# A change to a kernel

A Trainium2 kernel in Tile for eight cores. Each change is traced through the code before it is run; then its result is given, and at the end why.

## The inputs

From the reference program:

~~~python
D_MODEL = 1024
BATCH = 1
SEQ = 1024
DEPTH = 2
CTX_LEN = 256
GRID_W = 64
BLOCK = 128
WINDOW = 128
ROPE_BASE = 10000.0
EPS = 1e-6
NEG_INF = -1e30
H_A = 8
HKV_A = 2
G_A = H_A // HKV_A
HD_A = 64
SCALE_A = HD_A ** -0.5
H_B = 8
Q_LORA = 384
KV_LORA = 256
NOPE_B = 64
ROPE_B = 32
V_B = 64
SCALE_B = (NOPE_B + ROPE_B) ** -0.5
W_C = 512
CONV_K = 3
W_BRANCH = 512
IN_SIZES = (H_A * HD_A, HKV_A * HD_A, HKV_A * HD_A, W_BRANCH,
            Q_LORA, KV_LORA, ROPE_B, W_BRANCH,
            W_C, W_C, W_C, W_BRANCH,
            D_MODEL, D_MODEL, D_MODEL)
D_IN = sum(IN_SIZES)
kernel_name = "hybrid_gated_branch_diffusion_trunk"
_drawn_inputs = setup_float32
def setup_float32(seed: int = 0) -> dict:
    key = jax.random.key(0)
    ks = jax.random.split(key, 17)
    f32 = jnp.float32
    def nrm(k, shape, scale):
        return jax.random.normal(k, shape, f32) * scale
    return {
        "x": nrm(ks[0], (BATCH, SEQ, D_MODEL), 1.0),
        "c": nrm(ks[1], (BATCH, D_MODEL), 1.0),
        "ctx": nrm(ks[2], (BATCH, CTX_LEN, D_MODEL), 1.0),
        "c_ctx": nrm(ks[3], (D_MODEL,), 1.0),
        "w_mod": nrm(ks[4], (DEPTH, D_MODEL, 3 * D_MODEL), 0.5 * D_MODEL ** -0.5),
        "b_mod": nrm(ks[5], (DEPTH, 3 * D_MODEL), 0.01),
        "g_pre": 1.0 + nrm(ks[6], (DEPTH, D_MODEL), 0.05),
        "g_post": 1.0 + nrm(ks[7], (DEPTH, D_MODEL), 0.05),
        "w_in": nrm(ks[8], (DEPTH, D_MODEL, D_IN), D_MODEL ** -0.5),
        "sink": nrm(ks[9], (DEPTH, H_A), 1.0),
        "g_qa": 1.0 + nrm(ks[10], (DEPTH, Q_LORA), 0.05),
        "w_qb": nrm(ks[11], (DEPTH, Q_LORA, H_B * (NOPE_B + ROPE_B)), Q_LORA ** -0.5),
        "g_kva": 1.0 + nrm(ks[12], (DEPTH, KV_LORA), 0.05),
        "w_kvb": nrm(ks[13], (DEPTH, KV_LORA, H_B * (NOPE_B + V_B)), KV_LORA ** -0.5),
        "conv_w": nrm(ks[14], (DEPTH, CONV_K, W_C), CONV_K ** -0.5),
        "w_branch": nrm(ks[15], (DEPTH, 3, W_BRANCH, D_MODEL), W_BRANCH ** -0.5),
        "w_o": nrm(ks[16], (DEPTH, D_MODEL, D_MODEL), D_MODEL ** -0.5),
    }
def setup_float32(seed=0):
    import zlib
    import numpy as np
    out = dict(_drawn_inputs(seed))
    spreads = {}
    factors = {'b_mod': 3.01, 'g_post': 2.71, 'sink': 8.0, 'g_qa': 8.0, 'g_kva': 8.0}
    for name, (base, spread) in spreads.items():
        noise = np.random.default_rng([zlib.crc32(name.encode()), seed]).standard_normal(out[name].shape)
        drawn = base * np.exp(spread * noise) if base else spread * noise
        out[name] = jnp.asarray(drawn.astype(out[name].dtype))
    for name, factor in factors.items():
        out[name] = (out[name] * factor).astype(out[name].dtype)
    return out
def setup_inputs():
    return {k: jnp.asarray(v).astype(jnp.bfloat16) for k, v in setup_float32(0).items()}
~~~

## The kernel

This version passes the check below. Parts that the changes do not touch are left out, as marked.

~~~python
import numpy as np
import ml_dtypes
import concourse.bass as bass
from concourse import mybir
from concourse.kernels.custom_comms.mesh import tile_mesh_allgather_device, tile_mesh_alltoall_device
F16 = mybir.dt.float16
BF = mybir.dt.bfloat16
F32 = mybir.dt.float32
ALU = mybir.AluOpType
ACTF = mybir.ActivationFunctionType
AX = mybir.AxisListType.X
GROUPS = [list(range(8))]
EPS = 1e-6
TK = 160
NW = 8
O_LK = 0
O_QL = 320
O_KR = 800
# ... lines 19 to 27 left out
def _tables():
# ... lines 29 to 40 left out
    tab = np.zeros((8, 128, 416), np.float32)
# ... lines 42 to 44 left out
    for r in range(8):
        t = slice(r * 128, (r + 1) * 128)
        tab[r, :, 0:128] = np.tile(ca[:, t], (4, 1))
        tab[r, :, 128:256] = np.tile(sa[:, t], (4, 1))
# ... lines 49 to 79 left out
def kernel(tc, ins, outs):
    nc = tc.nc
    V, A, P, T = nc.vector, nc.scalar, nc.gpsimd, nc.tensor
# ... lines 83 to 101 left out
    with es:
        cp = es.enter_context(tc.tile_pool(name="const", bufs=1))
        wp = es.enter_context(tc.tile_pool(name="wring", bufs=NW))
        ap = es.enter_context(tc.tile_pool(name="act", bufs=1))
        sp = es.enter_context(tc.tile_pool(name="scr", bufs=2))
# ... lines 107 to 111 left out
        def mmt():
            return pmm.tile([128, 512], F32, name="mm", tag="mm")
# ... lines 114 to 119 left out
        epsb = {}
# ... lines 121 to 153 left out
        def wload(l, c0, n=512, gate=None):
# ... lines 155 to 175 left out
        def wload_small(l, W):
# ... lines 177 to 179 left out
            src = ins["w_qb"][l].rearrange("(k p) c -> p k c", p=128)
# ... lines 181 to 183 left out
        def wload_rest(l, W, gate_at, gate):
# ... lines 185 to 194 left out
            def wbload(i):
                t = wp.tile([128, 4, 1024], BF, name="w", tag="w")
                src = ins["w_branch"][l, i].rearrange("(k p) c -> p k c", p=128)
                for k in range(4):
                    dma(t[:, k:k + 1, :], src[:, k:k + 1, :])
# ... lines 200 to 202 left out
            src = ins["w_o"][l].rearrange("(k p) c -> p k c", p=128)
            for i in range(2):
                t = wtile()
                for k in (0, 2, 4, 6):
                    dma(t[:, k:k + 2, :], src[:, k:k + 2, i * 512:(i + 1) * 512])
                W["o"].append(t)
        tab = cp.tile([128, 416], F32, name="tab")
        nc.sync.dma_start(out=tab[:], in_=tab_d[bass.ds(pid_sp, 1), :, :].rearrange("o p f -> (o p) f"))
        Er = cp.tile([64, 128], F32, name="Er")
        nc.sync.dma_start(out=Er[:], in_=E_d[:, :])
        perm = cp.tile([128, 128], F16, name="perm")
        nc.sync.dma_start(out=perm[:], in_=perm_d[:, :])
        o1024 = cp.tile([128, 128], BF, name="o1024")
        V.memset(o1024[:], 1.0 / 1024)
        o256 = cp.tile([128, 128], BF, name="o256")
        V.memset(o256[:], 1.0 / 256)
# ... lines 219 to 221 left out
        pt = pT.tile([128, 512], BF, name="pt", tag="T")
# ... lines 223 to 225 left out
        A.activation(th[:], cT, ACTF.Tanh, scale=0.5)
        sc = ap.tile([128, 16], F32, name="sc")
        V.scalar_tensor_tensor(sc[:], th[:], 1.0, cT, ALU.add, ALU.mult)
        V.tensor_scalar(sc[:], sc[:], 0.5, None, ALU.mult)
        sc4 = ap.tile([128, 4, 8], F16, name="sc4")
        V.tensor_copy(out=sc4[:, 0:2, :], in_=sc[:].rearrange("p (c k) -> p c k", c=2))
        V.tensor_tensor(sc4[:, 2:4, :], sc[:].rearrange("p (c k) -> p c k", c=2), sc4[:, 0:2, :], ALU.subtract)
        mymod = sp.tile([4, 2, 384], F32, name="mymod", tag="u", bufs=1)
        allmod = [ap.tile([96, 128], F32, name="allmod%d" % i) for i in range(2)]
        state = {}
        def mod_part(l):
            ps = mmt()
# ... lines 238 to 241 left out
            tile_mesh_allgather_device(tc, allmod[l][:], mymod[:, l, :], "R c (j p) -> S (R c j) p", sizes={"j": 3},
                                       replica_groups=GROUPS, stream="mod%d" % l)
        class Gather:
            def __init__(self, out, src, stream, **pat):
                self.out, self.src, self.pat = out, src, pat
                self.cm = tc.collective(replica_groups=GROUPS, shared_outs=[out], sems=1, stream=stream)
                self.cc = self.cm.__enter__()
            def send(self):
                (recv,) = self.cc.sems
                inc = self.cc.remote_dma_broadcast_einops(self.out, self.src, remote_sem=recv, **self.pat)
# ... lines 252 to 256 left out
        xT = ap.tile([128, 8, TK], F32, name="xT")
        for (src, n, off) in ((xin, 128, 0), (cin, 32, 128)):
            pt = pT.tile([128, 8, n], BF, name="pt", tag="T")
            for k in range(8):
                T.transpose(pt[:, k, :], src[:, k * 128:(k + 1) * 128], idbf[0:n, 0:n])
            V.tensor_copy(out=xT[:, :, off:off + n], in_=pt[:])
        pt = pT.tile([128, 512], BF, name="pt", tag="T")
# ... lines 264 to 266 left out
        V.tensor_copy(out=vec[:], in_=pt[:, 0:90])
        cw = cp.tile([128, 2, 3, 4], F32, name="cw")
        V.tensor_copy(out=cw[:].rearrange("p a b c -> p (a b c)"), in_=pt[:, 128:152])
# ... lines 270 to 273 left out
        V.tensor_scalar(gqa[:], vec[:, 80:86], float(1.5 ** 0.5), None, ALU.mult)
        gkva = vec[:, 86:90]
        modc = cp.tile([128, 2, 24, 2], F32, name="modc")
        av = cp.tile([128, 2, 8, 2], F32, name="av")
        gg = cp.tile([128, 2, 8, 2], F32, name="gg")
        def mod_cols(l):
            ps = mmt()
            T.matmul(ps[:, 0:48], lhsT=allmod[l][:], rhs=sel[:], start=True, stop=True)
            V.tensor_tensor(modc[:, l, :, :], ps[:, 0:48].rearrange("p (g c) -> p g c", c=2),
                            bmod[:, l, :].unsqueeze(2).broadcast_to([128, 24, 2]), ALU.add)
            V.scalar_tensor_tensor(av[:, l], modc[:, l, 8:16, :], 1.0,
                                   gpre[:, l, :].unsqueeze(2).broadcast_to([128, 8, 2]), ALU.add, ALU.mult)
            V.tensor_tensor(gg[:, l], modc[:, l, 16:24, :],
                            gpost[:, l, :].unsqueeze(2).broadcast_to([128, 8, 2]), ALU.mult)
        def warm(n):
            ps = mmt()
            for _ in range(n):
                T.matmul(ps[:], lhsT=o1024[:], rhs=o1024[:, 0:1].broadcast_to([128, 512]), start=True, stop=True)
        def rms_stats(sq, nk, ones, eps, n):
            st = mmt()
            for k in range(nk):
                T.matmul(st[:, 0:n], lhsT=ones[:], rhs=sq[:, k, 0:n], start=(k == 0), stop=(k == nk - 1))
# ... lines 296 to 315 stand in the diff
            for k in (0, 4):
                A.activation(sq[:, k:k + 4, 0:n], xT[:, k:k + 4, a:b], ACTF.Square)
            return rms_stats(sq, 8, o1024, EPS, n)
        def parts(a, b):
            r = []
            if a < 128:
                r.append((0, a, min(b, 128)))
            if b > 128:
                r.append((1, max(a, 128), b))
            return r
        def h_gen(l, h, a, b, rs):
            n = b - a
            g = 2 if n > 64 else 4
            for k0 in range(0, 8, g):
                u = sp.tile([128, g, TK if g == 2 else 64], F32, name="xh", tag="mb")
                V.tensor_tensor(u[:, :, 0:n], xT[:, k0:k0 + g, a:b], rs[:, 0:n].unsqueeze(1).broadcast_to([128, g, n]), ALU.mult)
                for i in range(g):
                    k = k0 + i
                    for c, aa, bb in parts(a, b):
                        o, x_ = h[:, k, aa:bb], u[:, i, aa - a:bb - a]
                        if c == 0 and k % 2 == 1:
                            A.activation(o, x_, ACTF.Identity, bias=modc[:, l, k, c:c + 1], scale=av[:, l, k, c:c + 1])
                        else:
                            V.tensor_scalar(o, x_, av[:, l, k, c:c + 1], modc[:, l, k, c:c + 1], ALU.mult, ALU.add)
# ... lines 340 to 355 left out
        def lat_norm(l, mine, st):
            psA, psB, n, nq, a, b, bq = st
            sqa = sp.tile([128, 3, TK], BF, name="sqa", tag="sql")
            A.activation(sqa[:, 0:2, 0:n], psA[:, 0:2 * n].rearrange("p (i t) -> p i t", i=2), ACTF.Square)
            R = sp.tile([64, TK], F32, name="R", tag="R")
            V.tensor_tensor(R[:, 0:n], psA[0:64, 2 * n:3 * n], tab[0:64, 256 + a:256 + b], ALU.mult)
            rsa = rms_stats(sqa, 2, o256, EPS, n)
            if nq > 0:
                sqb = sp.tile([128, 3, TK], BF, name="sqb", tag="sql")
                A.activation(sqb[:, :, 0:nq], psB[:, 0:3 * nq].rearrange("p (i t) -> p i t", i=3), ACTF.Square)
                rsb = rms_stats(sqb, 3, o256, EPS * 1.5, nq)
            ps = mmt()
            T.matmul(ps[:, 0:n], lhsT=Er[:], rhs=R[:, 0:n], start=True, stop=True)
            A.copy(mine[64:128, O_KR + a:O_KR + b], ps[64:128, 0:n])
            for i in range(2):
                V.scalar_tensor_tensor(mine[:, O_LK + i * TK + a:O_LK + i * TK + b], psA[:, i * n:(i + 1) * n],
                                       gkva[:, 2 * l + i:2 * l + i + 1], rsa[:, 0:n], ALU.mult, ALU.mult)
            for i in range(3 if nq > 0 else 0):
                V.scalar_tensor_tensor(mine[:, O_QL + i * TK + a:O_QL + i * TK + bq], psB[:, i * nq:(i + 1) * nq],
                                       gqa[:, 3 * l + i:3 * l + i + 1], rsb[:, 0:nq], ALU.mult, ALU.mult)
        def akv_x(l, W, h, mine):
# ... lines 377 to 382 left out
            kA = sp.tile([128, 128], F16, name="kA", tag="kA", bufs=1)
            A.copy(kA[:], ps[:, 0:128])
            A.copy(mine[:, O_VA:O_VA + 128], ps[:, 128:256])
            t2 = sp.tile([128, 128], F32, name="t2", tag="t2", bufs=1)
            P.tensor_tensor(t2[:], kA[:], tab[:, 0:128], ALU.mult)
            mh = mine[:, O_H:O_H + 32].rearrange("p (k c) -> p k c", c=4)
            P.tensor_copy(out=mh[:, :, 0:2], in_=h[:, :, 0:128:127])
            return kA, t2
        def akv_c(l, W, h, mine):
            ps = mmt()
# ... lines 393 to 397 left out
            A.copy(mine[:, O_KA + 128:O_KA + 160], ps[:, 0:32])
            A.copy(mine[:, O_VAC:O_VAC + 32], ps[:, 32:64])
            mh = mine[:, O_H:O_H + 32].rearrange("p (k c) -> p k c", c=4)
            P.tensor_copy(out=mh[:, :, 2:4], in_=h[:, :, 128:160:31])
        def akv_rot(kA, t2, mine):
            ps = mmt()
            T.matmul(ps[:, 0:128], lhsT=perm[:], rhs=kA[:], start=True, stop=True)
            t1 = sp.tile([128, 128], F32, name="t1", tag="t1", bufs=1)
            V.tensor_tensor(t1[:], ps[:, 0:128], tab[:, 128:256], ALU.mult)
            return V.tensor_tensor(mine[:, O_KA:O_KA + 128], t1[:], t2[:], ALU.add).ins.name
        units = []
        debt = [0.0]
        def fill(us):
            debt[0] += us
            while units and debt[0] > 0.3 * units[0][0]:
                c, f = units.pop(0)
# ... lines 414 to 421 left out
        rs = h_stats(0, TK)
# ... lines 423 to 453 left out
        def layer(l, W, h, mine, Wn):
# ... lines 455 to 464 left out
                    def f(i=i, wt=wt, c=c):
                        o = i % per
                        if o == 0:
                            box["ps"] = mmt()
                        ps = box["ps"]
                        for k in range(8):
                            T.matmul(ps[:, o * n:(o + 1) * n], lhsT=wt[:, k, c:c + 128], rhs=rhs[:, k, 0:n],
                                     start=(k == 0), stop=(k == 7))
                        if o == per - 1 or i == len(wts) - 1:
                            evac(i - o, o + 1, ps[:, 0:(o + 1) * n].rearrange("p (i t) -> p i t", i=o + 1))
# ... lines 475 to 520 left out
            tga, tgb, tgc = at([128, 8, TK], "tga"), at([128, 8, TK], "tgb"), at([128, 8, TK], "tgc")
# ... lines 522 to 526 left out
            P.tensor_copy(out=latc[:], in_=rx[:, :, O_LK:O_LK + 2 * TK].rearrange("p r (k t) -> p k r t", k=2)[:, :, :, 128:160])
            A.copy(kx[64:128], rx[64:128, :, O_KR:O_KR + 128])
            lk = rx[:, :, O_LK:O_LK + 2 * TK].rearrange("p r (k t) -> p r k t", k=2)
            lq = rx[:, :, O_QL:O_QL + 3 * TK].rearrange("p r (k t) -> p r k t", k=3)
# ... lines 531 to 533 left out
            def kproj(r0, rn):
                ps = smt()
                for k in range(2):
                    T.matmul(ps[0:64, 0:rn * TK], lhsT=wkvb[:, k, 0:64], rhs=lk[:, r0:r0 + rn, k, :],
                             start=(k == 0), stop=(k == 1))
                pv = ps[0:64, 0:rn * TK].rearrange("p (r t) -> p r t", r=rn)
                A.copy(kx[0:64, r0:r0 + rn, :], pv[:, :, 0:128])
# ... lines 541 to 550 left out
            def vproj(v):
                ps = mmt()
# ... lines 553 to 556 left out
                A.copy(v[:, 0:8, :], ps[:].rearrange("p (t d) -> p t d", t=8))
                ps = mmt()
# ... lines 559 to 584 left out
            P.tensor_copy(out=hC[:, :, 0:1], in_=hl[:, 0, :, 1:2])
            P.tensor_copy(out=hC[:, :, 129:130], in_=hl[:, 2, :, 0:1])
            if not last:
                P.tensor_copy(out=hC[:, :, 130:131], in_=hl[:, 0, :, 3:4])
                P.tensor_copy(out=hC[:, :, 163:164], in_=hl[:, 2, :, 2:3])
                P.tensor_copy(out=hC[:, :, 131:163], in_=h[:, :, 128:160])
            P.tensor_copy(out=hC[:, :, 1:129], in_=h[:, :, 0:128])
# ... lines 592 to 594 left out
            P.tensor_copy(out=vcT[:], in_=rx[:, :, O_VAC:O_VAC + 32])
            for kv in range(2):
                for b in (0, 64):
                    P.tensor_copy(out=kd[b:b + 64, kv, 384:640].rearrange("p (r t) -> p r t", r=8),
                                  in_=rx[kv * 64:kv * 64 + 64, :, O_KA + 128:O_KA + 160])
            P.tensor_copy(out=vwin[:], in_=every[:, bass.ds(pid_pl, 3), O_VA:O_VA + 128])
            for kv in range(2):
                for b in (0, 64):
                    P.tensor_copy(out=kd[b:b + 64, kv, 0:384].rearrange("p (r t) -> p r t", r=3),
# ... lines 604 to 607 left out
            def cc_evac(i0, g, pv):
                A.copy(ccs[:, i0:i0 + g, 0:NC], pv)
            def uc_evac(i0, g, pv):
                V.tensor_tensor(zz[:, i0:i0 + g, 0:NC], pv, ccs[:, i0:i0 + g, 0:NC], ALU.mult)
            units.extend(proj_units([(W["cc"], i * 128) for i in range(4)], NC, hC, cc_evac, 2))
            units.extend(proj_units([(W["uc"], i * 128) for i in range(4)], NC, hC, uc_evac, 2))
            yzA, yzB, yzC = at([128, 4, TK], "yzA"), at([128, 4, TK], "yzB"), at([128, 4, TK], "yzC")
            def conv(i):
                def f():
                    cv = sp.tile([128, 164], F32, name="cv", tag="cv")
                    c1 = cv[:, 1:NC - 1]
                    V.tensor_scalar(c1, zz[:, i, 0:NC - 2], cw[:, l, 0, i:i + 1], None, ALU.mult)
                    for t in (1, 2):
                        V.scalar_tensor_tensor(c1, zz[:, i, t:NC - 2 + t], cw[:, l, t, i:i + 1], c1, ALU.mult, ALU.add)
                    P.tensor_tensor(yzC[:, i, 0:128], cv[:, 1:129], bz[:, i, 0:128], ALU.mult)
                    if not last:
                        P.tensor_tensor(yzC[:, i, 128:160], cv[:, 131:163], bz[:, i, 128:160], ALU.mult)
                return f
            if not last:
                units.append((1.6, lambda: mod_part(1)))
            gcu = gate_units(W["gc"], tgc)
            for i in range(4):
                units.extend(gcu[2 * i:2 * i + 2])
                units.append((0.0, conv(i)))
            units.extend(gate_units(W["gb"], tgb))
            macc = sp.tile([128, 8, TK], F32, name="macc", tag="u", bufs=1)
            def merge_units(bi, yz, tg, first, n):
                us = []
                box = {}
                per = 2 if n > 128 else 4
                for dt in range(8):
                    def f(dt=dt):
                        o = dt % per
                        if o == 0:
                            box["ps"] = mmt()
                        ps = box["ps"]
                        for k in range(4):
                            T.matmul(ps[:, o * n:(o + 1) * n], lhsT=W["br"][bi][:, k, dt * 128:(dt + 1) * 128],
                                     rhs=yz[:, k, 0:n], start=(k == 0), stop=(k == 3))
                        if o == per - 1:
                            c0 = dt - o
                            pv = ps[:, 0:per * n].rearrange("p (i t) -> p i t", i=per)
                            ma = macc[:, c0:c0 + per, 0:n]
                            if first:
                                V.scalar_tensor_tensor(ma, tg[:, c0:c0 + per, 0:n], 1.0, pv, ALU.add, ALU.mult)
                            else:
                                tmp = sp.tile([128, 4, 128], F32, name="mb", tag="mb")
                                tv = tmp[:].rearrange("p a b -> p (a b)")[:, 0:per * n].rearrange("p (i t) -> p i t", i=per)
                                V.scalar_tensor_tensor(tv, tg[:, c0:c0 + per, 0:n], 1.0, pv, ALU.add, ALU.mult)
                                P.tensor_tensor(ma, ma, tv, ALU.add)
                    us.append((4 * n / 1950.0, f))
                return us
# ... lines 660 to 665 stand in the diff
                cx = {}
                def bc(v):
                    return v.unsqueeze(2).broadcast_to([128, 8, 32])
                def c_tmp():
                    t = sp.tile([128, 8, 32], F32, name="cx", tag="cx")
                    return t[:]
                def c_init():
                    P.memset(mn[0:64, O_KR:O_KR + TK], 0.0)
                    P.memset(mn[:, O_QL:O_QL + 3 * TK].rearrange("p (i t) -> p i t", i=3)[:, :, 128:160], 0.0)
                    P.memset(mn[:, O_H:O_H + 32], 0.0)
                    mod_cols(1)
                    yo = sp.tile([128, 4, 32], F16, name="yo", tag="yo", bufs=1)
                    V.tensor_tensor(yzB[0:64, :, 128:160], yRc[:, 0::2, :], szB[0:64, :, 128:160], ALU.mult)
                    V.tensor_copy(out=yo[64:128], in_=yRc[:, 1::2, :])
                    V.tensor_tensor(yzB[64:128, :, 128:160], yo[64:128], szB[64:128, :, 128:160], ALU.mult)
                def c_merge(bi, yz, tg):
                    def f():
                        ps = mmt()
                        for dt in range(8):
                            for k in range(4):
                                T.matmul(ps[:, dt * 32:(dt + 1) * 32], lhsT=W["br"][bi][:, k, dt * 128:(dt + 1) * 128],
                                         rhs=yz[:, k, 128:160], start=(k == 0), stop=(k == 3))
                        t = c_tmp()
# ... lines 689 to 695 stand in the diff
                    return f
                def c_out(half):
                    def f():
                        if half == 0:
                            cx["ps"] = mmt()
                        ps = cx["ps"]
                        for i in range(half * 4, half * 4 + 4):
                            for k in range(8):
                                T.matmul(ps[:, i * 32:(i + 1) * 32], lhsT=W["o"][half][:, k, (i % 4) * 128:(i % 4 + 1) * 128],
                                         rhs=cx["m"][:, k, :], start=(k == 0), stop=(k == 7))
                        if half == 1:
                            pv = ps[:, 0:256].rearrange("p (i t) -> p i t", i=8)
                            cx["sq"] = sp.tile([128, 8, 32], BF, name="sqc", tag="sqc")
                            A.activation(cx["sq"][:], pv, ACTF.Square)
                            cx["og"] = c_tmp()
                            V.tensor_tensor(cx["og"], pv, bc(gg[:, 0, :, 1]), ALU.mult)
                    return f
                def c_stat(ones, nk):
                    ps = mmt()
# ... lines 715 to 737 stand in the diff
                                     start=(k == 0 and i == 0), stop=(k == 7), skip_group_check=True)
                        T.matmul(ps[0:64, 128:160], lhsT=Wn["kr"][:, k, :], rhs=hh[:, k, :], start=False, stop=(k == 7),
                                 skip_group_check=True)
                        T.matmul(ps[:, 64:96], lhsT=wkv[:, k, 256:384], rhs=hh[:, k, :], start=False, stop=(k == 7),
# ... lines 742 to 768 stand in the diff
            lpA = at([128, 8, 2], "lpA", F32)
            nmA = at([128, 8], "nmA", F32)
            y32B = sp.tile([128, 10, 64], F32, name="y32B", tag="mt")
            y32A = sp.tile([128, 8, 64], F32, name="y32A", tag="mt")
            ysend = at([64, 8, 128], "ysend")
            yR = at([64, 8, 128], "yR")
            ysc, yRc = at([64, 8, 32], "ysc"), at([64, 8, 32], "yRc")
            vctx = at([128, 2, 128], "vctx")
            jobs = []
            deferred = []
            yc_cc = None if last else Gather(yRc[:], ysc[:], "yc", rearrange="R p S t -> S p R t")
            def b_job(t):
                def mk(c):
                    def f():
                        S = smt()
                        if t >= 8:
                            T.matmul(S[:, 0:256], lhsT=qcf[:, (t - 8) * 128:(t - 7) * 128], rhs=kcf, start=True, stop=True)
                            return S[:, 0:256]
                        q = qxf[:, t * 128:(t + 1) * 128]
                        if c < 2:
                            T.matmul(S[:], lhsT=q, rhs=kxf[:, c * 512:(c + 1) * 512], start=True, stop=True)
                            return S[:]
                        T.matmul(S[:, 0:256], lhsT=q, rhs=kcf, start=True, stop=True)
                        return S[:, 0:256]
                    return f
                kts = list(range(10)) if t < 8 else [8, 9]
                def pv(y, prT):
                    for j, kt in enumerate(kts):
                        T.matmul(y, lhsT=prT[:, j * 128:(j + 1) * 128], rhs=vB[:, kt, :], start=(j == 0), stop=(j == len(kts) - 1))
                    A.copy(y32B[:, t, :], y)
                return dict(chunks=[mk(c) for c in range(3 if t < 8 else 1)], third=None, lp=lpB[:, t, :], nT=len(kts), pv=pv,
                            eng=(0, 0))
            def b_finish(t0, n):
                lB = sp.tile([128, 10], F32, name="lB", tag="lB")
                V.tensor_reduce(lB[:, 0:n], lpB[:, t0:t0 + n, :], axis=AX, op=ALU.add)
                rl = sp.tile([128, 10], F32, name="rl", tag="rl")
                V.reciprocal(rl[:, 0:n], lB[:, 0:n])
                y16 = sp.tile([128, 10, 64], F16, name="y16", tag="yA16", bufs=1)
                V.tensor_tensor(y16[:, 0:n, :], y32B[:, t0:t0 + n, :], rl[:, 0:n].unsqueeze(2).broadcast_to([128, n, 64]), ALU.mult)
# ... lines 808 to 813 left out
                else:
                    V.tensor_copy(out=ysend[:], in_=pt[:])
                    state["y"].send()
                    if not last:
                        state["cc"] = Gather(every[:, 1:9, :], mn[:], "lat", repeat="R p f -> S p R f")
            def open_y():
                while not last and "mod1" not in state:
                    c, f = units.pop(0)
                    f()
                state["y"] = Gather(yR[:], ysend[:], "y", rearrange="R p S t -> S p R t")
# ... lines 824 to 828 left out
            def a_job(hh):
                kv, j, b = hh // 4, hh // 2, (hh % 2) * 64
                def c0():
# ... lines 832 to 841 left out
                def pv(y, prT):
                    for kt in range(5):
                        vv = vwin[:, kt, kv * 64:(kv + 1) * 64] if kt < 3 else vctx[:, kt - 3, kv * 64:(kv + 1) * 64]
                        T.matmul(y, lhsT=prT[:, kt * 128:(kt + 1) * 128], rhs=vv, start=(kt == 0), stop=(kt == 4))
                    A.copy(y32A[:, hh, :], y)
                return dict(chunks=[c0, c1], third=nsink[:, 8 * l + hh:8 * l + hh + 1], nm=nmA[:, hh:hh + 1], lp=lpA[:, hh, :],
                            nT=5, pv=pv, eng=(0,))
            def a_finish(h0, n, between=None):
# ... lines 850 to 853 left out
                A.activation(e, e, ACTF.Exp)
                lA = sp.tile([128, 8], F32, name="lA", tag="lA")
                V.tensor_reduce(lA[:, 0:n], lpA[:, hs, :], axis=AX, op=ALU.add)
                V.tensor_tensor(e, lA[:, 0:n], e, ALU.add)
                rA = sp.tile([128, 8], F32, name="rA", tag="rA")
                V.reciprocal(rA[:, 0:n], e)
                yA16 = sp.tile([128, 8, 64], F16, name="yA16", tag="yA16", bufs=1)
                V.tensor_tensor(yA16[:, 0:n, :], y32A[:, hs, :], rA[:, 0:n].unsqueeze(2).broadcast_to([128, n, 64]), ALU.mult)
# ... lines 862 to 866 left out
                V.tensor_tensor(yzA[:, h0 // 2:(h0 + n) // 2, 0:128], pt[:, 0:64 * n].rearrange("p (i t) -> p i t", i=n // 2),
                                szA[:, h0 // 2:(h0 + n) // 2, 0:128], ALU.mult)
            def ac_job(half):
                lc = sp.tile([128, 1], F32, name="lc", tag="lc")
                nm = sp.tile([128, 1], F32, name="nmx", tag="nmx")
                def c0():
# ... lines 873 to 879 left out
                def pv(y, prT):
# ... lines 881 to 893 left out
                    def done():
# ... lines 895 to 899 left out
                        V.tensor_tensor(yzA[:, half * 2:half * 2 + 2, 128:160], pz[:].rearrange("p (i t) -> p i t", i=2),
                                        szA[:, half * 2:half * 2 + 2, 128:160], ALU.mult)
                    deferred.append(done)
                return dict(chunks=[c0], third=skc[:, half:half + 1], nm=nm[:], lp=lc[:], nT=2, pv=pv, eng=(0,), defers=True)
            fp = 8 * pe
            def yzb_make():
                yRo = at([128, 4, 128], "yRo", tag="ccs")
                V.tensor_tensor(yzB[0:64, :, 0:128], yR[:, 0::2, :], szB[0:64, :, 0:128], ALU.mult)
                V.tensor_copy(out=yRo[64:128], in_=yR[:, 1::2, :])
                V.tensor_tensor(yzB[64:128, :, 0:128], yRo[64:128], szB[64:128, :, 0:128], ALU.mult)
                future[0] = 0.0
                units.extend(merge_units(1, yzB, tgb, False, 128))
# ... lines 912 to 923 left out
            def job_nm(job):
# ... lines 925 to 929 left out
                if m is None:
                    m = sp.tile([128, 1], F32, name="nmt", tag="nmt", bufs=4)[:]
# ... lines 932 to 936 left out
            def job_exp(job):
                pr = sp.tile([128, 1280], F16, name="pr", tag="pr")
                off = 0
                for i, S in enumerate(job["S"]):
                    w = S.shape[-1]
                    A.activation(pr[:, off:off + w], S, ACTF.Exp, bias=job["m"], accum_out=job["lp"][:, i:i + 1])
                    off += w
                job["pr"] = pr
            def job_T(job, t0, n, eng):
# ... lines 946 to 953 left out
                else:
                    A.copy(o, pt[:, 0:n * 128])
            def issue(job, n):
                if "S" not in job:
                    job["S"], job["todo"] = [], list(job["chunks"])
                    job["nmc"] = sp.tile([128, 3], F32, name="nmc", tag="nmc", bufs=4)
                got = []
                while n > 0 and job["todo"]:
                    S = job["todo"].pop(0)()
                    got.append((len(job["S"]), S))
                    job["S"].append(S)
# ... lines 965 to 969 left out
            def step(old, mid, nxt, nn):
# ... lines 971 to 982 left out
                    if t0 == 0:
                        if ahead:
                            maxima(nn, ahead)
                        fill_pt()
                if mid is not None and mid["nT"] > 5:
                    fill_pt()
                if old is not None:
                    old["pv"](y[:], old["prT"])
                    todo, deferred[:] = deferred[:-1] if old.get("defers") else deferred[:], \
                        deferred[-1:] if old.get("defers") else []
# ... lines 993 to 998 stand in the diff
                    job["after"] = []
                    seq.append(job)
                else:
                    seq[-1]["after"].append(job)
            pts = [sum((3 if j["nT"] == 10 else 2) for j in seq)]
            def fill_pt():
                fill((sum(c for c, _ in units) - debt[0] + future[0]) / max(pts[0], 1))
                pts[0] -= 1
            old = mid = None
            for i, job in enumerate(seq + [None, None]):
# ... lines 1009 to 1014 stand in the diff
                n = b - a
                for c0 in (0, 4):
                    ps = mmt()
                    for i in range(4):
                        for k in range(4):
                            T.matmul(ps[:, i * n:(i + 1) * n], lhsT=W["br"][0][:, k, (c0 + i) * 128:(c0 + i + 1) * 128],
                                     rhs=yzA[:, k, a:b], start=(k == 0), stop=(k == 3))
                    pv = ps[:, 0:4 * n].rearrange("p (i t) -> p i t", i=4)
                    tmp = sp.tile([128, 4, 128], F32, name="mb", tag="mb")
                    tv = tmp[:, :, 0:n]
                    V.scalar_tensor_tensor(tv, tga[:, c0:c0 + 4, a:b], 1.0, pv, ALU.add, ALU.mult)
                    V.tensor_tensor(m16[:, c0:c0 + 4, a:b], macc[:, c0:c0 + 4, a:b], tv, ALU.add)
            if last:
                merge(0, 128)
                fin = sp.tile([128, 1024], BF, name="fin", tag="mt")
                ss = sp.tile([128, 2], F32, name="ss", tag="ss")
                po = []
                for c in range(2):
                    ps = smt()
                    for k in range(8):
                        T.matmul(ps[:], lhsT=m16[:, k, 0:128], rhs=W["o"][c][:, k, :], start=(k == 0), stop=(k == 7))
                    j_ = sp.tile([128, 512], BF, name="junk", tag="sq")
                    A.activation(j_[:], ps[:], ACTF.Square, accum_out=ss[:, c:c + 1])
                    po.append(ps)
                s1 = sp.tile([128, 1], F32, name="s1", tag="s1")
                V.tensor_tensor(s1[:], ss[:, 0:1], ss[:, 1:2], ALU.add)
                rf = sp.tile([128, 1], F32, name="rf", tag="rf")
                A.activation(rf[:], s1[:], ACTF.Abs_reciprocal_sqrt, bias=epsb[float(16 * EPS)], scale=1.0 / 1024)
                for c in range(2):
                    sl = slice(c * 512, (c + 1) * 512)
                    t = sp.tile([128, 512], F32, name="tf", tag="u", bufs=1)
                    V.scalar_tensor_tensor(t[:], po[c][:], rf[:], ggrow[:, sl], ALU.mult, ALU.mult)
                    V.tensor_tensor(fin[:, sl], t[:], xtok[:, sl], ALU.add)
                return fin
            hn = ap.tile([128, 8, TK], F16, name="h", tag="h")
            mn, lat_cc = state["mn"], state["cc"]
            def out_mm(a, b):
                n = b - a
                og = [sp.tile([128, 4, 128], F32, name="og", tag="pr") for _ in range(2)]
                sq = sp.tile([128, 8, 64], BF, name="sq", tag="sq")
                late = []
                for c0 in (0, 4):
                    ps = smt()
                    for i in range(4):
                        for k in range(8):
                            T.matmul(ps[:, i * n:(i + 1) * n], lhsT=W["o"][c0 // 4][:, k, i * 128:(i + 1) * 128],
                                     rhs=m16[:, k, a:b], start=(k == 0), stop=(k == 7))
                    A.activation(sq[:, c0:c0 + 4, 0:n], ps[:, 0:4 * n].rearrange("p (i t) -> p i t", i=4), ACTF.Square)
                    for i in range(4):
                        def f(i=i, c0=c0, ps=ps):
                            A.activation(og[c0 // 4][:, i, 0:n], ps[:, i * n:(i + 1) * n], ACTF.Copy,
                                         scale=gg[:, l, c0 + i, (a >= 128) * 1:(a >= 128) * 1 + 1])
                        if c0 == 0:
                            f()
                        else:
                            late.append(f)
                return og, sq, late
            def out_stats(a, b, sq):
                return rms_stats(sq, 8, o1024, 16 * EPS, b - a)
            def out_res(a, b, og, rs):
                n = b - a
                for c0 in (0, 4):
                    o = og[c0 // 4][:, :, 0:n]
                    V.tensor_tensor(o, o, rs[:, 0:n].unsqueeze(1).broadcast_to([128, 4, n]), ALU.mult)
# ... lines 1079 to 1087 stand in the diff
            out_res(*H0, og0, rs0)
# ... lines 1089 to 1100 stand in the diff
            st1 = lat_mm(1, Wn, hn, mn, *H1, 128)
            kA, t2 = akv_x(1, Wn, hn, mn)
            lat_norm(1, mn, st1)
            state["mine1"] = akv_rot(kA, t2, mn)
            lat_cc.send()
            wload_rest(1, W1, "ga", state["mine1"])
            def xtok_unit(k0):
                def f():
                    ps = mmt()
                    for k in range(4):
                        T.transpose(ps[:, k * 128:(k + 1) * 128], xT[:, k0 + k, 0:128], id32[:])
                    A.copy(xtok[:, k0 * 128:(k0 + 4) * 128], ps[:])
                return f
            def ggt_unit():
                ps = mmt()
                T.transpose(ps[0:8, 0:128], gg[:, 1, :, 0], id32[:])
                A.copy(ggT[:], ps[0:8, 0:128])
                P.tensor_tensor(ggrow[0:8, :].rearrange("p (k t) -> p k t", k=8), ggT[:].unsqueeze(1).broadcast_to([8, 8, 128]),
                                id32[0:8, 0:8].unsqueeze(2).broadcast_to([8, 8, 128]), ALU.mult)
            def ggrow_unit():
                pss = []
                for c in range(2):
                    ps = mmt()
                    T.matmul(ps[:], lhsT=ones32[0:8, :], rhs=ggrow[0:8, c * 512:(c + 1) * 512], start=True, stop=True)
                    pss.append(ps)
                for c in range(2):
                    A.copy(ggrow[:, c * 512:(c + 1) * 512], pss[c][:])
            state["late0"] = [(0.2, ggt_unit), (1.0, xtok_unit(0)), (1.0, xtok_unit(4))]
            state["late"] = [(2.2, ggrow_unit)]
            return hn, mn
        h, mine = layer(0, W0, h, mine, W1)
        fin = layer(1, W1, h, mine, None)
        allo = every[:].rearrange("p r f -> p (r f)")[:, 0:8192].bitcast(BF).rearrange("p (r f) -> p r f", r=8)
        tile_mesh_allgather_device(tc, allo, fin[:], "R p f -> S p R f", replica_groups=GROUPS)
        nc.sync.dma_start(out=outs[0][0].rearrange("(r p) d -> p r d", p=128), in_=allo)
~~~

## The check

Each version is built for the chip and then run in the instruction-level simulator with its race detector on. The run must end, and the outputs must be finite and agree with the reference within bounds. A version can fail by a data race, a semaphore race, a deadlock, NaN or inf, wrong values, a read of memory that it has not written, or a refusal by the build. The simulator fills memory that was never written with NaN and refuses most reads of bytes that still belong to an earlier tile. Tile gives a tile its slot at its first write; tiles of one tag take their slots in the order in which the code first writes them, while other ready work may be reordered; a deadlock over slots is found when the kernel is built.

## Change 1, to the kernel above

~~~diff
--- before.py
+++ after.py
@@ -296,20 +296,6 @@
             rs = sp.tile([128, TK], F32, name="rs", tag="rs")
             A.activation(rs[:, 0:n], st[:, 0:n], ACTF.Abs_reciprocal_sqrt, bias=epsb[float(eps)])
             return rs
-        I32 = mybir.dt.int32
-        def dve_rsqrt(src, eps, n):
-            v = sp.tile([128, 32], F32, name="rv", tag="rv")
-            y = sp.tile([128, 32], F32, name="ry", tag="ry")
-            w = sp.tile([128, 32], F32, name="rw", tag="rw")
-            vv, yy, ww = v[:, 0:n], y[:, 0:n], w[:, 0:n]
-            V.tensor_scalar(vv, src, float(eps), None, ALU.add)
-            V.tensor_scalar(ww.bitcast(I32), vv.bitcast(I32), 1, None, ALU.logical_shift_right)
-            V.tensor_scalar(yy.bitcast(I32), ww.bitcast(I32), -1, 0x5f3759df, ALU.mult, ALU.add)
-            for _ in range(3):
-                V.scalar_tensor_tensor(ww, yy, -0.5, yy, ALU.mult, ALU.mult)
-                V.tensor_tensor(ww, ww, vv, ALU.mult)
-                V.scalar_tensor_tensor(yy, ww, 1.5, yy, ALU.add, ALU.mult)
-            return y
         def h_stats(a, b):
             n = b - a
             sq = sp.tile([128, 8, n], BF, name="sq", tag="sq" if n <= 64 else "mt")
@@ -660,6 +646,7 @@
             if last:
                 units.extend(state["late"])
             units.extend(merge_units(2, yzC, tgc, True, N))
+            slow = []
             if not last:
                 mn = ap.tile([128, FR], F16, name="mine", tag="mine")
                 state["mn"] = mn
@@ -689,7 +676,7 @@
                         V.scalar_tensor_tensor(t, tg[:, :, 128:160], 1.0, ps[:, 0:256].rearrange("p (i t) -> p i t", i=8),
                                                ALU.add, ALU.mult)
                         if bi == 1:
-                            V.tensor_tensor(macc[:, :, 128:160], macc[:, :, 128:160], t, ALU.add)
+                            P.tensor_tensor(macc[:, :, 128:160], macc[:, :, 128:160], t, ALU.add)
                         else:
                             cx["m"] = sp.tile([128, 8, 32], F16, name="m16c", tag="m16c", bufs=1)
                             V.tensor_tensor(cx["m"][:], macc[:, :, 128:160], t, ALU.add)
@@ -715,23 +702,26 @@
                     for k in range(nk):
                         T.matmul(ps[:, 0:32], lhsT=ones[:], rhs=cx["sq"][:, k, :], start=(k == 0), stop=(k == nk - 1))
                     return ps[:, 0:32]
+                def c_rs(ones, nk, eps):
+                    rs = sp.tile([128, 32], F32, name="rsc", tag="rsc")
+                    A.activation(rs[:], c_stat(ones, nk), ACTF.Abs_reciprocal_sqrt, bias=epsb[float(eps)])
+                    return rs
                 def c_res():
-                    rs = dve_rsqrt(c_stat(o1024, 8), 16 * EPS, 32)
-                    V.tensor_tensor(cx["og"], cx["og"], rs[:].unsqueeze(1).broadcast_to([128, 8, 32]), ALU.mult)
-                    V.tensor_tensor(xT[:, :, 128:160], xT[:, :, 128:160], cx["og"], ALU.add)
+                    rs = c_rs(o1024, 8, 16 * EPS)
+                    P.tensor_tensor(cx["og"], cx["og"], rs[:].unsqueeze(1).broadcast_to([128, 8, 32]), ALU.mult)
+                    P.tensor_tensor(xT[:, :, 128:160], xT[:, :, 128:160], cx["og"], ALU.add)
                     cx["sq"] = sp.tile([128, 8, 32], BF, name="sqc", tag="sqc")
-                    A.activation(cx["sq"][:], xT[:, :, 128:160], ACTF.Square)
+                    P.tensor_tensor(cx["sq"][:], xT[:, :, 128:160], xT[:, :, 128:160], ALU.mult)
                 def c_h():
-                    rs = dve_rsqrt(c_stat(o1024, 8), EPS, 32)
+                    rs = c_rs(o1024, 8, EPS)
                     t = c_tmp()
-                    V.tensor_tensor(t, xT[:, :, 128:160], rs[:].unsqueeze(1).broadcast_to([128, 8, 32]), ALU.mult)
-                    V.tensor_tensor(t, t, bc(av[:, 1, :, 1]), ALU.mult)
+                    P.tensor_tensor(t, xT[:, :, 128:160], rs[:].unsqueeze(1).broadcast_to([128, 8, 32]), ALU.mult)
+                    P.tensor_tensor(t, t, bc(av[:, 1, :, 1]), ALU.mult)
                     cx["h"] = sp.tile([128, 8, 32], F16, name="hnc", tag="m16c", bufs=1)
-                    V.tensor_tensor(cx["h"][:], t, bc(modc[:, 1, 0:8, 1]), ALU.add)
+                    P.tensor_tensor(cx["h"][:], t, bc(modc[:, 1, 0:8, 1]), ALU.add)
                 def c_lat():
                     hh, wkv = cx["h"], Wn["kv"]
                     ps = mmt()
-                    cx["ps"] = ps
                     for k in range(8):
                         for i in range(2):
                             T.matmul(ps[:, i * 32:(i + 1) * 32], lhsT=wkv[:, k, i * 128:(i + 1) * 128], rhs=hh[:, k, :],
@@ -742,27 +732,26 @@
                                  skip_group_check=True)
                         T.matmul(ps[:, 96:128], lhsT=wkv[:, k, 384:512], rhs=hh[:, k, :], start=False, stop=(k == 7),
                                  skip_group_check=True)
-                    cx["sq"] = sp.tile([128, 8, 32], BF, name="sqc", tag="sqc")
-                    A.activation(cx["sq"][:, 0:2, :], ps[:, 0:64].rearrange("p (i t) -> p i t", i=2), ACTF.Square)
                     lc32 = c_tmp()
                     cx["l"] = lc32
-                    V.tensor_copy(out=lc32[:, 0:4, :], in_=ps[:, 0:128].rearrange("p (i t) -> p i t", i=4))
-                    V.tensor_copy(out=lc32[0:64, 4, :], in_=ps[0:64, 128:160])
+                    A.copy(lc32[:, 0:4, :], ps[:, 0:128].rearrange("p (i t) -> p i t", i=4))
+                    A.copy(lc32[0:64, 4, :], ps[0:64, 128:160])
+                    cx["sq"] = sp.tile([128, 8, 32], BF, name="sqc", tag="sqc")
+                    P.tensor_tensor(cx["sq"][:, 0:2, :], lc32[:, 0:2, :], lc32[:, 0:2, :], ALU.mult)
+                    cx["R"] = sp.tile([64, TK], F32, name="R", tag="R")
+                    P.tensor_tensor(cx["R"][:, 0:32], lc32[0:64, 4, :], tab[0:64, 384:416], ALU.mult)
                     P.tensor_copy(out=mn[:, O_KA + 128:O_KA + 160], in_=lc32[:, 2, :])
                     P.tensor_copy(out=mn[:, O_VAC:O_VAC + 32], in_=lc32[:, 3, :])
                 def c_norm():
                     lc32 = cx["l"]
-                    rs = dve_rsqrt(c_stat(o256, 2), EPS, 32)
+                    ps = mmt()
+                    T.matmul(ps[:, 0:32], lhsT=Er[:], rhs=cx["R"][:, 0:32], start=True, stop=True)
+                    A.copy(mn[64:128, O_KR + 128:O_KR + 160], ps[64:128, 0:32])
+                    rs = c_rs(o256, 2, EPS)
                     for i in range(2):
-                        V.scalar_tensor_tensor(mn[:, O_LK + i * TK + 128:O_LK + i * TK + 160], lc32[:, i, :],
-                                               gkva[:, 2 + i:3 + i], rs[:], ALU.mult, ALU.mult)
-                    R = sp.tile([64, TK], F32, name="R", tag="R")
-                    V.tensor_tensor(R[:, 0:32], lc32[0:64, 4, :], tab[0:64, 384:416], ALU.mult)
-                    ps = mmt()
-                    T.matmul(ps[:, 0:32], lhsT=Er[:], rhs=R[:, 0:32], start=True, stop=True)
-                    A.copy(mn[64:128, O_KR + 128:O_KR + 160], ps[64:128, 0:32])
-                units.extend([(0.3, c_init), (0.9, c_merge(1, yzB, tgb)), (0.9, c_merge(0, yzA, tga)), (0.8, c_out(0)),
-                          (0.8, c_out(1)), (0.6, c_res), (0.6, c_h), (1.0, c_lat), (0.6, c_norm)])
+                        P.tensor_scalar(lc32[:, i, :], lc32[:, i, :], gkva[:, 2 + i:3 + i], None, ALU.mult)
+                        P.tensor_tensor(mn[:, O_LK + i * TK + 128:O_LK + i * TK + 160], lc32[:, i, :], rs[:], ALU.mult)
+                slow = [c_init, c_merge(1, yzB, tgb), c_merge(0, yzA, tga), c_out(0), c_out(1)]
             nqt = 8 if last else 10
             lpB = at([128, 10, 3], "lpB", F32)
             V.memset(lpB[:], 0.0)
@@ -993,6 +982,10 @@
                     for f in todo + old["after"]:
                         f()
                 fill_pt()
+                if slow and len(units) == 0 or pts[0] <= 10:
+                    for f in slow[:1]:
+                        slow.pop(0)
+                        f()
             seq = []
             for job in jobs:
                 if isinstance(job, dict):
@@ -1009,6 +1002,8 @@
                 step(old, mid, job, seq[i + 1] if i + 1 < len(seq) else None)
                 old, mid = mid, job
             a_finish(4, 4, fill_all)
+            while slow:
+                slow.pop(0)()
             A.activation(junk0[:], ept[:, 0:1], ACTF.Abs_reciprocal_sqrt)
             m16 = at([128, 8, 128], "m16", tag="ysend")
             def merge(a, b):
@@ -1079,9 +1074,11 @@
                     V.tensor_tensor(xT[:, c0:c0 + 4, a:b], xT[:, c0:c0 + 4, a:b], o, ALU.add)
             H0, H1 = (0, 64), (64, 128)
             merge(*H0)
+            c_res()
             merge(*H1)
             og0, sq0, late0 = out_mm(*H0)
             rs0 = out_stats(*H0, sq0)
+            c_h()
             og1, sq1, late1 = out_mm(*H1)
             for f in late0:
                 f()
@@ -1089,12 +1086,13 @@
             rs1 = out_stats(*H1, sq1)
             for f in late1:
                 f()
-            warm(2)
+            c_lat()
             rh0 = h_stats(*H0)
             out_res(*H1, og1, rs1)
-            warm(2)
+            warm(1)
             h_gen(1, hn, *H0, rh0)
             rh1 = h_stats(*H1)
+            c_norm()
             st0 = lat_mm(1, Wn, hn, mn, *H0, 128)
             h_gen(1, hn, *H1, rh1)
             lat_norm(1, mn, st0)
~~~

### Trace

1. Hunks in order.
   - `dve_rsqrt` goes, with tags `rv`, `ry`, `rw`.
   - `slow = []` is set for both layers.
   - In `c_merge(1)` the add on `macc[:, :, 128:160]` moves to `P`.
   - `c_rs` is new (tag `rsc`, [128,32] F32). `c_res` and `c_h` use it, with `P` for elementwise work.
   - `c_lat` evacuates PSUM with `A.copy`, then squares and forms `cx["R"]` (tag `R`) on `P`.
   - `c_norm` reads `cx["R"]` and scales `lc32` in place.
   - The nine queued units become five entries in `slow`; four calls move to the tail of the layer.
   - `step` pops `slow`; a `while slow` drains it.
   - `c_res`, `c_h`, `c_lat`, `c_norm` are called inline, and three `warm(2)` positions shrink.

2. Removed helper. Its callers were `c_res`, `c_h`, `c_norm`; all three now call `c_rs`. No printed line still names it. Keys `epsb[float(16 * EPS)]` and `epsb[float(EPS)]` are the same ones used by `out_stats` and `h_stats` through `rms_stats`. Closed by `epsb[float(eps)]` there.

3. Does any new `P` instruction touch PSUM? The Trainium skill's PSUM page says GpSimd cannot.
   - `c_merge`: operands `macc` and `t`, both SBUF; the PSUM read stays on `V.scalar_tensor_tensor`.
   - `c_res`: `cx["og"]`, `rs`, `xT`, `cx["sq"]`, all from `sp` or `ap`.
   - `c_h`: `xT`, `rs`, `av`, `modc`, `t`, all SBUF.
   - `c_lat`: `lc32` is filled by `A.copy(lc32[:, 0:4, :], ps[:, 0:128]...)` and `A.copy(lc32[0:64, 4, :], ps[0:64, 128:160])`; `P` then reads `lc32` and `tab`.
   - `c_norm`: `lc32`, `gkva`, `rs`, and `mn`.

   No PSUM operand reaches `P`. Shapes: `bc(v)` gives [128,8,32]; `tab[0:64, 384:416]` is 32 columns of 416; `cx["R"][:, 0:32]` matches. Closed.

4. Names and first writes in the tail. `c_out(1)` writes `cx["sq"]` and `cx["og"]`; `c_res` reads both, then writes a new `sqc`. `c_h` reads that through `c_stat(o1024, 8)` and writes `cx["h"]`. `c_lat` reads `cx["h"]`, writes `cx["l"]`, `cx["sq"][:, 0:2]`, `cx["R"]`. `c_norm` reads rows 0:2 of `sq` only, since `nk` is 2. All of `slow` is drained by `while slow` before `c_res`. Row 4 of `lc32` above partition 64 is unwritten, and the only read is `lc32[0:64, 4, :]`. Closed.

5. Slots over the longer lifetimes.
   - `cx`, two slots: two merge temporaries, `og`, `c_h`'s `t`, `lc32`. The third needs the first merge temporary released, which happened in `c_merge(1)`; `lc32` needs `og`, last read in `c_res`.
   - `m16c`, one slot: `hnc` follows the reads in `c_out(0)` and `c_out(1)`, both earlier.
   - `R`: written in `c_lat`, read in `c_norm`; the next `R` is in `lat_norm(1, mn, st0)`, after `c_norm`.
   - `rsc`: three tiles, each consumed before the next but one.
   - `sqc`: `c_lat`'s third tile takes the slot of the one read in `c_res`.

   No tile waits on a later reader. Space falls: three 128-byte-row tags leave and one arrives.

6. PSUM `mm` slots. `c_lat` fills one bank with `start=(k == 0 and i == 0)` and evacuates at once. `c_norm` uses one bank, copied, then one for `c_stat`. `c_out(0)` keeps a bank open until `c_out(1)`, one step later, while a unit's `box["ps"]` may also be open. The next action on that unit list fills the same `box["ps"]` and evacuates it before another `mmt()` is requested by it, so two open banks suffice unless an unprinted user intervenes. The pool's `bufs` is left out, so that bound is not confirmed.

7. Trigger in `step`: `if slow and len(units) == 0 or pts[0] <= 10:` parses as `(slow and units empty) or pts <= 10`. With `slow` empty, `slow[:1]` is empty and nothing pops; layer 1 is safe. One entry goes per step.

8. Does the second arm run `c_merge(1)` before its producer? The merge reads `macc[:, :, 128:160]`, `tgb` and `yzB`. `macc` is first written by `merge_units(2, yzC, tgc, True, N)`, still in `units`. Formerly queue order put the merge behind those eight units; `pts[0] <= 10` does not require them finished.

   By the printed builders there are eight long b jobs, two short ones, eight a jobs and two ac jobs, if all are listed: 24 + 4 + 16 + 4 = 48 points. The first and last steps each add two `fill_pt` beyond the sum. With short jobs last, `pts` falls by 2 a step, so `c_init` fires at about 9 and `c_merge(1)` at about 7.

   `fill_pt` leaves roughly R·7/48 of starting work R, counting `future`. Merge 2 is 8·4·160/1950 = 2.6; merge 1, which follows it in the queue, is 8·4·128/1950 = 2.1. Merge 2 is finished at 7 if R·7/48 is near or below 2.1 plus the lookahead of up to 0.7 of a unit (0.2), that is R up to about 16.

9. R itself. If a gate unit costs like its 8 matmuls of 160 columns, 0.66, then `gb` and `gc` give 10.5; with both merges, 15.2, just inside. Any `cc`/`uc` work still queued would raise it, while `open_y` drains everything through `mod_part(1)` without charging `debt`. `proj_units` costs, the fill calls before the jobs and the job list are left out, so neither side is proved. If merge 2 were late, the add would read unwritten `macc`, the fault of class G.

10. `c_merge(0, yzA, tga)` reads `yzA[:, :, 128:160]`, written by the deferred `done` of `ac_job`. It fires at about 5 points. `done` runs a step after its job, so only ac jobs in the last few positions would be late; `seq` order is left out. The old units came before merge 1 in the queue and had the same need; by the first arm alone, removing 6.6 of queued work delays the merge rather than advancing it. `yzB` context columns come from `c_init`, which precedes in `slow`.

11. Ordering on `mn` and engines. `c_init` zeroes `mn[0:64, O_KR:...]`, the query context columns and `O_H`; later `c_norm` writes rows 64:128 of `O_KR` and the latent context columns, and `akv_x` the halo. `lat_cc.send()` stands after all of them. Tile supplies the waits, for `P`-to-`P` chains such as `t`, `t`, `cx["h"]` as well as across engines. `xT[:, :, 128:160]` is disjoint from the `H0` and `H1` columns. Closed.

12. Numerics. The square root now uses the table function already used by `rms_stats`; squares are still stored in BF. In `c_norm` the product is reassociated in F32 before the F16 write. `R` is still F32. No material difference follows.

13. Weighing. Operands, names, slots and the send order hold. The riskiest new access is the early read of `macc` in `c_merge(1)`. Its safety rests on the pacing through `fill((sum(c for c, _ in units) - debt[0] + future[0]) / max(pts[0], 1))`, which on the printable estimate empties merge 2 narrowly in time. A pass is forecast, with unwritten `macc` or `yzA` the main alternative.

Verdict before the run: it passes the check (chance of passing: 70 in 100).

### Result

The version read memory that it had not written, or went out of bounds.

~~~text
concourse.bass_interp.WorkerFailure: Worker process crashed during simulation: 1 (exit code 1), 2 (exit code 1), 3 (exit code 1), 4 (exit code 1), 5 (exit code 1), 7 (exit code 1), 8 (exit code 1)
Worker 1 raised RuntimeError: Attempt to read data for sbuf tensor macc_778 (id: 120) accessed memory that's potentially conflicting with
- mymod_175 (line 233, id: 26)
(The other workers' errors are in this exception's `raised`, and on stderr.)
~~~

## Trying a fix

Step 8 found it: `macc_778`, which layer 0's `c_merge(1)` reads, lacks merge 2's columns 128:160, and those bytes still belong to `mymod_175` (line 233, tag `u`, one slot). `pts[0] <= 10` alone must not release `slow`; merge 2's queue must be empty too.

~~~diff
--- before.py
+++ after.py
@@ -983,5 +983,5 @@
                         f()
                 fill_pt()
-                if slow and len(units) == 0 or pts[0] <= 10:
+                if slow and len(units) == 0 and pts[0] <= 10:
                     for f in slow[:1]:
                         slow.pop(0)
~~~

Merge 2 enters `units` before any step, so an empty queue means that all of `macc` is written. Otherwise `while slow` runs the entries after `a_finish(4, 4, fill_all)`, which likely empties the queue. No entry fires earlier than before, and the tail calls still follow. The remaining risk is `yzA[:, :, 128:160]`, if an ac job stands late in `seq`, or a fault in the new tail that the crash hid. Chance of passing: 80 in 100.

The patched version passed the check.

The run confirms that the patched version passes the check; it was not run on a chip. Requiring an empty `units` cures the fault, but is stricter than the read needs: it also waits for any queued merge 1 work, and `pts[0] <= 10` now bars an earlier release. Spreading `slow` over the steps may shrink, with more left to `while slow`. The `while slow` loop does not test `units`; for entries left to it, the order rests on `fill_all`, whose lines are left out. Nothing printed makes `c_merge(0, yzA, tga)` wait for the deferred `done`.

## Why change 1 failed

The rule, from the check's text: most reads of bytes that still belong to an earlier tile are refused, as this one was. The two conditions joined by `or` let `c_merge(1, yzB, tgb)` run with merge 2 still queued. Before the change, `units.pop(0)` took merge 2 first. A chip would be harmed: stale numbers would be added, and merge 2's `first` branch would later overwrite the sum.

The trace in hindsight. Step 8 reached the right line and asked the right question. Step 9 went wrong: "just inside" rested on an assumed 0.66 per gate unit and on leaving `cc`/`uc` out, and step 13 turned that into safety by pacing. Eight `cc`/`uc` units at that cost add about 5.3, giving R near 20.5, above step 8's limit of 16; whether they were already drained is not printed.

No estimate was needed: `pts[0] <= 10` tests nothing about `units`, and that arm decides only while units remain. The patched version adds that test.

Step 1 miscounts: the diff changes two `warm(2)` positions, not three; one becomes `c_lat()` and the other `warm(1)`. Step 10 also miscounts: the nine old units cost 6.5, not 6.6. Its argument that less queued work delays the merge uses the first arm only, where the second decides. Step 5 follows tags `cx`, `m16c`, `R`, `rsc` and `sqc`, but never names `u`, which `macc` shares with `mymod`. Step 12 says that the product in `c_norm` is reassociated; both versions multiply `lc32` by `gkva` first and then by `rs`.

To carry over. When work leaves a first-in, first-out list for a second list released by a counter, check that the release condition, or code that always runs before the release, guarantees that the producers still in the first list have run. A cost estimate does not establish that order.
